# A change to a kernel

A Trainium2 kernel in raw Bass. Each change is traced through the code before it is run; then its result is given, and at the end why.

## The inputs

From the reference program:

~~~python
D_MODEL = 1024
BATCH = 1
SEQ = 256
DEPTH = 1
N_META = 16
RET_HEADS = 8
RET_QK_DIM = 128
RET_V_DIM = 128
RET_CHUNK = 128
ROPE_BASE = 10000.0
LRU_WIDTH = D_MODEL
LRU_BLOCKS = 4
LRU_BLOCK = LRU_WIDTH // LRU_BLOCKS
CONV_WIDTH = 4
LRU_C = 8.0
FFN_HIDDEN = ((8 * D_MODEL // 3 + 255) // 256) * 256
RET_QK = RET_HEADS * RET_QK_DIM
RET_V = RET_HEADS * RET_V_DIM
IN_COLS = 2 * RET_QK + 2 * RET_V + 2 * LRU_WIDTH + 2 * D_MODEL
NORM_EPS = 1e-6
CHUNK = 64
D_MIX = D_MODEL
D_MLSTM = D_MIX // 2
N_MLSTM_HEADS = 4
DH_MLSTM = D_MLSTM // N_MLSTM_HEADS
CONV_W = 4
D_GMLP = D_MIX - D_MLSTM
N_GMLP_GROUPS = 8
DG_GMLP = D_GMLP // N_GMLP_GROUPS
GMLP_BLOCK = 128
D_IN = 4 * D_MLSTM + 2 * N_MLSTM_HEADS + 2 * D_GMLP
N_EXPERT_GROUPS = 4
EXPERTS_PER_GROUP = 8
N_EXPERTS = N_EXPERT_GROUPS * EXPERTS_PER_GROUP
TOP_K = 2
D_FF_EXPERT = 512
MOE_BLOCK = 128
EPS = 1e-6
_drawn_inputs = setup_inputs
def setup_inputs(seed=0):
    out = dict(first_inputs(seed))
    for name, value in second_inputs(seed + 1).items():
        if name != "x":
            out[name + "_2"] = value
    return out
def setup_inputs(seed=0):
    import zlib
    import numpy as np
    out = dict(_drawn_inputs(seed))
    spreads = {}
    factors = {'lru_ba': 64.0,
     'lru_bx': 44.841,
     'b_igate_2': 64.0,
     'g_mlstm_out_2': 12.014,
     'g_gmlp_v_2': 49.28,
     'b_spatial_2': 64.0,
     'g_gmlp_out_2': 11.611,
     'b_router_group_2': 48.812,
     'b_router_expert_2': 24.703,
     'final_g_2': 8.382,
     'ffn_norm_w': 2.741,
     'norm2_g_2': 7.123}
    for name, (base, spread) in spreads.items():
        noise = np.random.default_rng([zlib.crc32(name.encode()), seed]).standard_normal(out[name].shape)
        drawn = base * np.exp(spread * noise) if base else spread * noise
        out[name] = __import__('jax').numpy.asarray(drawn.astype(out[name].dtype))
    for name, factor in factors.items():
        out[name] = (out[name] * factor).astype(out[name].dtype)
    return out
~~~

## The kernel

This version passes the check below. Parts that the changes do not touch are left out, as marked.

~~~python
from contextlib import ExitStack
import numpy as np
import concourse.bass as bass
from concourse import mybir
F32 = mybir.dt.float32
F32R = mybir.dt.float32r
ALU = mybir.AluOpType
ACT = mybir.ActivationFunctionType
AX = mybir.AxisListType
P = 128
D = 1024
KT = D // P
T = 256
NM = 16
TT = T + NM
# ... lines 16 to 70 left out
class Tally:
    def __init__(self, sem):
        self.sem, self.n = sem, 0
# ... lines 74 to 102 left out
def weight_chunks(io):
    w1, w2 = io["w_in"][0], io["w_in_2"][0]
    order = [8, 9, 4, 5, 0, 1, 2, 3, 6, 7, 14, 15, 10, 11]
    out = [(w1, 0, KT, 512 * c, 512) for c in order]
    out += [(io["w_branch_lru"][0], 0, KT, 512 * n, 512) for n in range(2)]
    out += [(w1, 0, KT, 512 * c, 512) for c in (12, 13)]
    out += [(io["w_branch_ret"][0], 0, KT, 512 * n, 512) for n in range(2)]
    out += [(io["w_out"][0], 0, KT, 512 * n, 512) for n in range(2)]
    for j in range(7):
        n = 512 if j < 5 else 256
        if j < 6:
            out.append((io["w_ffn_in"][0], 0, KT, 512 * j, n))
        if j:
            out.append((io["w_ffn_out"][0], 4 * (j - 1), 4 if j < 6 else 2, 0, 1024))
        if j < 6:
            out.append((io["w_ffn_in"][0], 0, KT, FH + 512 * j, n))
    out += [(w2, 0, KT, c, 512) for c in (0, 512, 2056, 2568, 1024, 1536)]
    out += [(io["w_out_2"][0], 0, KT, 512 * n, 512) for n in range(2)]
    return out
def build(nc, io, out):
    with ExitStack() as ctx:
        def sb(name, shape, dt=F32):
            return ctx.enter_context(nc.sbuf_tensor(name, shape, dt))
        def sem(name):
            return ctx.enter_context(nc.semaphore(name))
        ring = sb("ring", [P, NS, 4096])
        R = sb("R", [P, NREG, RSZ])
# ... lines 130 to 134 left out
        wif = R[:, 0, 2112:2176].rearrange("p (k n) -> p k n", k=KT)
        wr = sb("wr", [P, KT, 36])
        rb = sb("rb", [P, 36])
        bif = sb("bif", [4, 2])
        sml = R[:, 5, 2048:2176]
        psum = [ctx.enter_context(nc.psum_tensor(f"pb{i}", [P, 512], F32)) for i in range(8)]
        with ExitStack() as cut:
# ... lines 142 to 144 left out
            ah, al = sbr("ah", [P, KT, TT]), sbr("al", [P, KT, TT])
            bh, bl = sbr("bh", [P, KT, T]), sbr("bl", [P, KT, T])
            st = cut.enter_context(nc.sbuf_tensor("st", [P, 4, 512], F32))
        ext, stay = sb("ext", [P, 8192]), sb("stay", [P, 6400])
        selt, sel2 = sb("selt", [P, 2, T], F32R), sb("sel2", [P, 2, 2, T], F32R)
        fill = sb("fill", [P, 512])
        tmpb = sb("tmpb", [P, 2, 512])
        wh8, wl8 = sb("wh8", [P, KT, 8], F32R), sb("wl8", [P, KT, 8], F32R)
# ... lines 153 to 157 left out
        def reg(i, cols=None, n=None):
            v = R[:, i, :]
            return v[:, 0:cols].rearrange("p (a b) -> p a b", a=n) if n else v
        def flat(v):
            return v.rearrange("p a b -> p (a b)")
        X = reg(0, 2048, 2)
        prow = [R[:, 9, 0:128], R[:, 9, 128:256]]
        w_lru = R[:, 6:8, :].rearrange("p a b -> p (a b)")[:, 0:4096].rearrange("p (a g k n) -> p a g k n", a=2, g=4, k=2)
        XS = reg(2, 2048, 2)
        xsm = R[0:NM, 5, 0:1024]
        square = flat(st[:, 2:4, :])
        lruT = R[:, 4, 0:8 * 275].rearrange("p (a b) -> p a b", a=8)
        lin, linm = reg(5, 2048, 2), R[0:NM, 2, 0:1024]
        vm = st[0:NM, 2:4, :].rearrange("p a b -> p (a b)")
        cT, rT, iT = reg(3, 8 * TT, 8), reg(8, 8 * TT, 8), reg(9, 8 * TT, 8)
        aT, tT = reg(4, 8 * TT, 8), reg(2, 8 * TT, 8)
        dec = reg(7)[:, 0:H1 * TT].rearrange("p (a b) -> p a b", a=H1)
        kT, qT, V = reg(1, 8 * TT, 8), reg(6, 2048, 8), reg(5, 2048, 2)
        O, GR, LG, GA, GB = reg(4, 2048, 2), reg(8, 2048, 2), reg(3, 2048, 2), reg(5, 2048, 2), reg(2, 2048, 2)
        ssq = sml[:, 48:64].rearrange("p (t h) -> p t h", t=2)
        zf = iT[:, :, NM:TT]
        spl, nspl, tmp8, ttt = sml[:, 16:24], sml[:, 24:32], sml[:, 32:40], sml[:, 40:48]
        neg, tri = R[:, 8, 0:256], R[:, 8, 256:384]
        sel = R[0:4, 8, 384:896].rearrange("p (h m) -> p h m", h=4)
        gv, fg, fnw = R[:, 8, 896:1408], R[:, 9, 0:1024], R[:, 3, 0:1024]
        wsp = R[:, 1, 1024:2048].rearrange("p (g s) -> p g s", g=8)
        sq = reg(1)[:, 1024:2048].rearrange("p (a b) -> p a b", a=2)
        QK, qkT, cqT = reg(3, 2048, 2), R[:, 4, 0:8 * 259].rearrange("p (a b) -> p a b", a=8), reg(5, 2048, 8)
        VE = R[:, 6, 0:2 * 4 * 132].rearrange("p (t h d) -> p t h d", t=2, h=4)
        SO, UG = reg(7, 1024, 2), R[:, 7, 1024:2048].rearrange("p (a b) -> p a b", a=2)
        VG = reg(1, 1024, 2)
        gif = sml[:, 112:128].rearrange("p (t c) -> p t c", t=2)
        acol = sml[:, 64:80].rearrange("p (t x h) -> p t x h", t=2, x=2)
        WS = R[:, 3, 0:1024].rearrange("p (g t) -> p g t", g=8)
        Y = reg(2, 2048, 2)
# ... lines 193 to 201 stand in the diff
            v = R[0:4, 9, 1024:2048] if j < 4 else R[0:4, 6, 1056:2080]
            return v.rearrange("p (j t) -> p j t", j=4)[:, j % 4, :]
        def gates2(i):
            return tmpb[:, i - 1, :]
        def prods(i):
            return st[:, i - 1, :]
        col, cuts = {}, []
        for page, names in enumerate((ROWS1, ROWS2)):
            at = 0
            for name, n in names:
                col[name] = page * P + at
                cuts.append((name, page, at, n))
                at += n
        assert [c for c in cuts if c[1] == 0][-1][2] + cuts[len(ROWS1) - 1][3] == P
        n_page2 = at
        def pc(name, i=0):
            return par[:, col[name] + i:col[name] + i + 1]
        col["both_norms"] = P + n_page2
        g2rows = par[:, P + n_page2 + KT:P + n_page2 + 2 * KT]
# ... lines 221 to 223 left out
            return src.rearrange("(r p) -> r p", p=P)
        s_desc, s_x, s_par, s_lru, s_c, s_dec = (sem(n) for n in ("d_desc", "d_x", "d_par", "d_lru", "d_c", "d_dec"))
        s_spa, s_c2, s_c3, s_out = (sem(n) for n in ("d_spa", "d_c2", "d_c3", "d_out"))
        s_ring = [sem(f"d_ring{i}") for i in range(NS + 4)]
        s_part, s_parT, s_lpad, s_spl, s_spa_ = (sem(n) for n in ("par_turned", "par_columns", "lru_pad", "splus", "splus_act"))
        s_sq, s_nv, s_np, s_xs, s_nt, s_nh, s_nl = (sem(n) for n in (
            "squares", "mean", "rstd", "x_scaled", "x_turned", "x_hi", "x_lo"))
        s_hi, s_lo, s_mm = sem("w_hi"), sem("w_lo"), sem("w_products")
        s_ea, s_ev = sem("out_by_act"), sem("out_by_dve")
        s_lt, s_lruT, s_conv, s_gm, s_gate = (sem(n) for n in ("lin_turned", "lruT", "conv", "gate_products", "gates"))
        s_sa, s_sc, s_sqr = sem("scan_act"), sem("scan_dve"), sem("scan_sqrt")
        s_rot, s_rt, s_qk = sem("rotated"), sem("rot_turned"), sem("qkT")
        s_hs, s_hd, s_ho, s_hc = (sem(n) for n in ("head_scores", "head_decayed", "head_out", "head_copied"))
        s_zt, s_zm, s_zh, s_zl = (sem(n) for n in ("z_turned", "z_product", "z_hi", "z_lo"))
        s_on, s_op, s_og = sem("o_mean"), sem("o_rstd"), sem("o_gated")
        s_gt, s_gh, s_gl = sem("go_turned"), sem("go_hi"), sem("go_lo")
# ... lines 240 to 246 stand in the diff
        s_wt, s_ws = sem("ws_turned"), sem("ws_masked")
        s_ms, s_md, s_me, s_mo, s_my = (sem(n) for n in ("m_scores", "m_weights", "m_exp", "m_out", "m_scaled"))
        s_vs, s_vn, s_vp, s_sp, s_gy = (sem(n) for n in ("vg_squares", "vg_dve", "vg_rstd", "spatial", "gated"))
        s_y, s_yp, s_yt, s_yh, s_yl = (sem(n) for n in ("y_dve", "y_rstd", "y_turned", "y_hi", "y_lo"))
        s_one = sem("ones")
        s_lg, s_rt_d, s_rt_a, s_rk = sem("logits"), sem("route_dve"), sem("route_act"), sem("ranks")
        s_sel, s_gx, s_xga, s_xgd = sem("selected"), sem("gathered"), sem("gather_act"), sem("gather_dve")
        s_ch, s_sg, s_hp, s_htp, s_ht = (sem(n) for n in ("chunk_used", "silu", "hidden", "hid_turned", "hidT"))
        s_ypa, s_ypd, s_cb, s_sw, s_swp, s_swt = (sem(n) for n in (
            "down_act", "down_dve", "combined", "sel_weights", "sel_turned", "swT"))
        s_pg, s_rx, s_rw, s_cf = (sem(n) for n in ("weight_positions", "route_exp_in", "route_weights", "route_flag"))
        s_eid, s_ln, s_lp, s_la = sem("block_experts"), sem("last_dve"), sem("last_rstd"), sem("last_squares")
        chunks = weight_chunks(io)
        N0 = len(chunks)
        assert N0 == len(PROJ)
        pieces, PIECES = [], []
# ... lines 263 to 321 left out
        def sync(e):
            e.dma_start(ident[:, :], io["ident"]).then_inc(s_x, 16)
            e.dma_start(xm, io["meta_tokens"]).then_inc(s_x, 16)
            for t in range(2):
                e.dma_start(X[:, t, :], io["x"][0, t * P:(t + 1) * P, :]).then_inc(s_x, 16)
# ... lines 327 to 350 left out
            def experts(NQ):
# ... lines 352 to 366 left out
                for i in range(2):
                    e.wait_ge(s_ln, 7 + i)
                    e.dma_start(out[0, i * P:(i + 1) * P, :], X[:, i, :]).then_inc(s_out, 16)
# ... lines 370 to 376 left out
        def gpsimd(e):
# ... lines 378 to 381 left out
            for i in range(3):
                m = SPAN[i][1]
                e.wait_ge(s_nv, i + 1)
                power(sml[0:m, i:i + 1], m).then_inc(s_np, 1)
# ... lines 386 to 389 left out
            for dst, src in (
# ... lines 391 to 398 left out
                    (g2rows, io["norm2_g_2"].rearrange("a (p k) -> p (a k)", k=KT))):
                e.dma_start(dst, src).then_inc(s_c, 16)
            e.wait_ge(s_gm, 16)
            e.dma_start(reg(7)[:, 0:H1 * TT], io["dec"]).then_inc(s_dec, 16)
            e.wait_ge(s_on, 1)
            power(sml[:, 48:64]).then_inc(s_op, 1)
            e.wait_ge(s_nv, 4)
            power(sml[:, 1:3]).then_inc(s_np, 1)
            e.dma_start(wsp, io["w_spatial_2"][0].rearrange("g t s -> t g s")).then_inc(s_spa, 16)
            for dst, src in ((neg, io["neg"]), (tri, io["tri"]), (R[0:4, 8, 384:896], io["sel"][0:4, :]),
                             (gv, io["g_gmlp_v_2"].partition_broadcast(P)[:, 0, :]),
                             (fnw, io["final_norm_w"].rearrange("(a n) -> a n", a=1).partition_broadcast(P)[:, 0, :]),
                             (fg, io["final_g_2"].rearrange("(a n) -> a n", a=1).partition_broadcast(P)[:, 0, :])):
                e.dma_start(dst, src).then_inc(s_c2, 16)
            e.wait_ge(s_f1, 3)
            power(sml[:, 108:110]).then_inc(s_f1p, 1)
            e.wait_ge(s_f1, 6)
            power(sml[:, 1:3]).then_inc(s_f1p, 1)
            e.wait_ge(s_vn, 1)
            power(vss).then_inc(s_vp, 1)
            e.wait_ge(s_y, 3)
            power(gss).then_inc(s_yp, 1)
            e.wait_ge(s_y, 9)
            power(yss).then_inc(s_yp, 1)
            e.wait_ge(s_y, N_YN)
            e.dma_start(tab, io["place"]).then_inc(s_c3, 16)
# ... lines 425 to 433 stand in the diff
                    power(sml[:, 110 + i:111 + i]).then_inc(s_lp, 1)
            e.wait_ge(s_cf, 2)
            over = e.value_load(flag[0:1, 0:1], min_val=0, max_val=1)
            with e.If(over == 1):
                experts()
            with e.Else():
                experts()
        def tensor(e):
            def turn(o, i, n):
                return e.transpose(o, i, ident[0:n, 0:n])
            def triple(o, x, kk, a, b, h, l, start, stop):
                e.matmul(o, x[0][:, kk, a:b], l, start=start, stop=False)
                e.matmul(o, x[1][:, kk, a:b], h, start=False, stop=False)
                return e.matmul(o, x[0][:, kk, a:b], h, start=False, stop=stop)
            def banks_free(p):
                if EA[p - 2] and p > 1:
                    e.wait_ge(s_ea, EA[p - 2])
# ... lines 451 to 471 left out
            def norm_turn():
                e.wait_ge(s_xs, 3)
                for k in range(KT):
# ... lines 475 to 494 left out
            UA, UB = (ah, al), (bh, bl)
# ... lines 496 to 685 left out
            def x_turn(name, j0, banks):
                for i in (1, 2):
                    e.wait_ge(*OUT[name, i])
                turn4(banks[0], X, j0).then_inc(s_nt, 2)
                turn4(banks[1], X, j0 + 2).then_inc(s_nt, 2)
# ... lines 691 to 702 left out
            for j in range(7):
# ... lines 704 to 731 left out
                if j == 6:
                    e.wait_ge(s_lo, cs[-1] + 1)
                    for n in range(2):
# ... lines 735 to 739 left out
                        if n == 0:
                            t.then_inc(s_dn, 1)
# ... lines 742 to 748 left out
            turn4(2, X, 0).then_inc(s_nt, 2)
            turn4(6, X, 2).then_inc(s_nt, 2)
            e.wait_ge(s_h2, 4)
            turn4(5, X, 4).then_inc(s_nt, 2)
            turn4(7, X, 6).then_inc(s_nt, 2)
# ... lines 754 to 759 left out
            for i in range(2):
                for k in range(KT):
                    t = triple(psum[2][:, 8 * i:8 * i + 8], UB, k, i * P, (i + 1) * P, wh8[:, k, :], wl8[:, k, :], k == 0,
                               k == KT - 1)
# ... lines 764 to 869 left out
                    y_turn(0)
                    e.wait_ge(s_yl, 4)
            banks_free(NAMES.index("o21"))
            for q, c in enumerate(pieces_of("o21")):
                piece("o21", c, UA, False)
                if q == 2:
                    e.wait_ge(s_yl, 4)
                    x_turn("o20", 0, (2, 5))
            x_turn("o21", 4, (6, 7))
            e.wait_ge(s_nh, 28)
            e.wait_ge(s_c, 144)
            for k in range(KT):
                if k >= 4:
                    e.wait_ge(s_nl, 21 + k)
                for i in range(2):
                    t = e.matmul(psum[i][:, 0:36], xT[:, k, i * P:(i + 1) * P], wr[:, k, :], start=k == 0, stop=k == KT - 1)
            t.then_inc(s_lg, 1)
# ... lines 887 to 897 stand in the diff
                def gather(g, kk):
                    b = 2 + kk % 2 if g == 0 else 2
                    e.wait_ge(s_sel, 5 * g + 5)
                    if g == 0 and kk >= 2:
                        e.wait_ge((s_xga, s_xgd)[kk % 2], 1)
                    if g:
                        if kk % 2:
                            e.wait_ge(s_xga, 2 * g + kk // 2 + 1)
                        elif g == 1 and kk == 0:
                            e.wait_ge(s_xga, 2)
                        else:
                            e.wait_ge(s_ypd, 2 * (2 * (g - 1) + kk // 2))
# ... lines 910 to 916 stand in the diff
                    e.wait_ge(s_sw, 4 * g + 4)
                    e.wait_ge(s_hp, 2 * g + 1)
                    for c in range(2):
                        for i in range(2):
                            t = turn(psum[1][:, (2 * c + i) * P:(2 * c + i + 1) * P], SW[:, i, c * P:(c + 1) * P], P)
                    t.then_inc(s_swp, 1)
                def products(m, b):
                    p, h = m // 6, m % 6 // 2
                    g, off = p // 2, (p % 2) * P
                    w = chunk_view(m)
                    e.wait_ge(*chunk_here(m))
                    for k in range(4):
                        kk = 4 * h + k
                        e.wait_ge((s_xga, s_xgd)[kk // 2 % 2], 2 * g + kk // 4 + 1)
                        for j in range(2):
                            t = e.matmul(psum[b][64 * j:64 * j + 64, :], XG[g % 2][:, kk, off + 64 * j:off + 64 * j + 64],
                                         w[:, j, k, :], start=kk == 0, stop=kk == 7)
# ... lines 934 to 991 left out
                e.wait_ge(s_xl, 2)
# ... lines 993 to 1026 left out
        def expert_tiles():
            SW, WCOL = R[:, 3, 1536:2048].rearrange("p (i n) -> p i n", i=2), sml[:, 16:18]
            XG = [R[:, a, 0:2048].rearrange("p (k n) -> p k n", k=8) for a in (2, 5)]
            YH, YL = flat(bl)[:, 0:1024], flat(bl)[:, 1024:2048]
            HT = R[:, 3, 0:512].rearrange("p (k n) -> p k n", k=4)
            return sel2[:, :, :, :], selt[:, :, :], WCOL, XG, YH, YL, SW, tmpb[:, 0, :], HT
        def scalar(e):
            Copy = ACT.Copy
# ... lines 1035 to 1037 left out
            def hi():
# ... lines 1039 to 1047 left out
                e.activation(cut_view(wh, c), ring_view(i)[:, k:k + kn, :], Copy).then_inc(s_hi, 1)
            def two(g, dst, b, sem_in, sem_out):
                e.wait_ge(sem_in, g % 4 + 1)
                e.activation(dst, psum[b][:, :].rearrange("p (a b) -> p a b", a=2), Copy).then_inc(sem_out, 1)
            def norm_hi():
                for k in range(KT):
                    e.wait_ge(s_nt, k + 1)
                    e.activation(ah[:, k, :], psum[k][:, 0:TT], Copy, scale=pc("mix_norm_w", k)).then_inc(s_nh, 1)
            def x_hi(r, j0, b, dst, scale):
                e.wait_ge(s_nt, 8 * r + j0 + 2)
                for k in (j0, j0 + 1):
                    e.activation(dst[:, k, :], psum[b][:, (k - j0) * T:(k - j0 + 1) * T], Copy,
                                 scale=pc(scale, k)).then_inc(s_nh, 1)
# ... lines 1061 to 1064 left out
            for i in range(3):
# ... lines 1066 to 1068 left out
                total(xm if i == 0 else X[:, i - 1, :], sml[0:m, i:i + 1], m).then_inc(s_sq, 1)
# ... lines 1070 to 1072 left out
            e.activation(tmp8, tmp8, ACT.Exp, scale=-1.0).then_inc(s_spa_, 1)
            e.wait_ge(s_spl, 3)
            e.activation(tmp8, tmp8, ACT.Ln).then_inc(s_spa_, 1)
            def lin_copy(c):
                for k in range(4 * c, 4 * c + 4):
                    e.wait_ge(s_lt, k + 1)
                    e.activation(lruT[:, k, 3:275], psum[6 + k % 2][:, 0:TT], Copy).then_inc(s_lruT, 1)
# ... lines 1080 to 1083 left out
            def lin_out(c):
                e.wait_ge(s_mm, ACC[f"lru{c}", 1])
                e.activation(lin[:, 0, c * 512:(c + 1) * 512], psum[1 + 3 * c][:, :], Copy).then_inc(s_ea, 1)
            def v_out(c):
                for x, i in enumerate((1, 2, 0)):
# ... lines 1089 to 1091 left out
                    e.activation(o, psum[3 * c + x][0:m, :], Copy).then_inc(s_ea, 1)
            def rot_copy(n):
# ... lines 1094 to 1099 left out
                e.activation(dst[:, 4 * c:4 * c + 4, a0:a0 + m],
                             psum[6 + n % 2][:, 0:4 * m].rearrange("p (h t) -> p h t", h=4), Copy).then_inc(s_qk, 1)
            def head_out(h):
# ... lines 1103 to 1111 left out
                e.activation(O[:, :, h * P:(h + 1) * P], psum[b][:, 0:2 * P].rearrange("p (a b) -> p a b", a=2),
                             Copy).then_inc(s_hc, 1)
            def gate_out(name, dst, c, func, scaled=False):
                b = PROJ[NAMES.index(name)][2]
                for i in (1, 2):
                    e.wait_ge(s_mm, ACC[name, i])
                    e.activation(dst[:, i - 1, c * 512:(c + 1) * 512], psum[b[i - 1]][:, :], func,
                                 scale=sml[:, i:i + 1] if scaled else 1.0).then_inc(s_ea, 1)
# ... lines 1120 to 1155 left out
            for k in range(KT):
                e.activation(aT[:, k, :], rT[:, k, :], ACT.Exp, scale=nspl[:, k:k + 1]).then_inc(s_sa, 1)
                e.activation(tT[:, k, :], rT[:, k, :], ACT.Tanh, scale=spl[:, k:k + 1]).then_inc(s_sa, 1)
# ... lines 1159 to 1164 left out
            e.activation(flat(tT[:, 0:4, :]), flat(rT[:, 0:4, :]), ACT.Sqrt, scale=2.0).then_inc(s_sqr, 1)
# ... lines 1166 to 1170 left out
            e.activation(flat(tT[:, 4:8, :]), flat(rT[:, 4:8, :]), ACT.Sqrt, scale=2.0).then_inc(s_sqr, 1)
# ... lines 1172 to 1207 left out
            def z_hi(half):
                for g in (2 * half, 2 * half + 1):
                    e.wait_ge(s_zm, g + 1)
                    e.activation(bh[:, 2 * g:2 * g + 2, :], zf[:, 2 * g:2 * g + 2, :], Copy).then_inc(s_zh, 1)
# ... lines 1212 to 1222 left out
            for q in range(4):
                if q == 1:
                    for g in range(4):
                        two(g, bh[:, 2 * g:2 * g + 2, :], (2, 5, 6, 7)[g], s_gt, s_gh)
# ... lines 1227 to 1244 left out
            for q in range(4):
                hi()
                if q == 2:
                    x_hi(1, 0, 2, bh, "ffn_norm_w")
                    x_hi(1, 2, 5, bh, "ffn_norm_w")
            for i in (1, 2):
                e.wait_ge(*OUT["wo1", i])
                e.wait_ge(s_sq, 2 + i)
                total(X[:, i - 1, :], sml[:, i:i + 1]).then_inc(s_sq, 1)
            def hidden_hi(j):
                nk = (512 if j < 5 else 256) // P
                for i in (1, 2):
                    e.wait_ge(s_ft, 2 * j + i)
                    e.activation(ah[:, 4 * (j % 2):4 * (j % 2) + nk, (i - 1) * P:i * P],
                                 psum[1 + i][:, 0:nk * P].rearrange("p (a c) -> p a c", a=nk), Copy).then_inc(s_fh, 1)
            for j in range(7):
                n = 512 if j < 5 else 256
                if j < 6:
                    for q, _ in enumerate(pieces_of(f"g{j}")):
# ... lines 1264 to 1266 left out
                        if j == 0 and q == 0:
                            x_hi(1, 4, 6, bh, "ffn_norm_w")
                            x_hi(1, 6, 7, bh, "ffn_norm_w")
                    if j == 0:
                        e.wait_ge(s_np, 4)
                    for i in (1, 2):
# ... lines 1273 to 1275 left out
                        e.activation(gates2(i)[:, 0:n], psum[i - 1][:, 0:n], ACT.Silu, scale=sml[:, i:i + 1]).then_inc(s_ea, 1)
# ... lines 1277 to 1285 left out
            for j0, b in ((0, 2), (2, 6), (4, 5), (6, 7)):
                x_hi(2, j0, b, bh, "both_norms")
            for i in range(2):
# ... lines 1289 to 1292 left out
                total(X[:, i, :], sml[:, 108 + i:109 + i]).then_inc(s_f1a, 1)
            e.wait_ge(s_c, 144)
            e.activation(wh8[:, :, :], wif, Copy).then_inc(s_w8h, 1)
            for c in range(2):
                for q in range(4):
                    hi()
                    if c == 0 and q == 1:
                        for i in range(2):
                            e.wait_ge(s_f1, i + 1)
                            e.wait_ge(s_f1a, 2 + i)
                            total(XS[:, i, :], sml[:, 1 + i:2 + i]).then_inc(s_f1a, 1)
# ... lines 1304 to 1306 left out
                e.activation(QK[:, 0, c * 512:(c + 1) * 512], psum[3 * c][:, :], Copy, scale=sml[:, 1:2]).then_inc(s_ea, 1)
            e.wait_ge(s_gif, 1)
            for i in range(2):
                t = e.activation(sml[:, 112 + 8 * i:120 + 8 * i], psum[2][:, 8 * i:8 * i + 8], Copy, scale=sml[:, 1 + i:2 + i])
# ... lines 1311 to 1315 left out
            e.activation(rows(2), rows(2), ACT.Exp, scale=-1.0).then_inc(s_ra, 1)
# ... lines 1317 to 1322 left out
            e.activation(rows(0), rows(0), ACT.Exp, scale=-1.0).then_inc(s_ra, 1)
# ... lines 1324 to 1329 left out
            e.activation(flat(cqT), flat(cqT), ACT.Silu).then_inc(s_cs, 1)
# ... lines 1331 to 1341 left out
            for i in (1, 2):
                e.wait_ge(s_mm, ACC["vm", i])
                e.activation(VE[:, i - 1, :, 0:128], psum[i - 1][:, :].rearrange("p (h d) -> p h d", h=4),
                             Copy, scale=sml[:, i:i + 1]).then_inc(s_ea, 1)
# ... lines 1346 to 1349 left out
            def y_hi(g, j0, b):
                e.wait_ge(s_yt, g + 1)
                for j in (j0, j0 + 1):
                    s_ = pc("g_mlstm_out_2", j) if j < 4 else pc("g_gmlp_out_2", j - 4)
                    t = e.activation(ah[:, j, 0:T], psum[b][:, (j - j0) * 256:(j - j0 + 1) * 256], Copy, scale=s_)
                t.then_inc(s_yh, 1)
            y_hi(0, 4, 2)
            y_hi(1, 6, 5)
            gate_out("so", SO, 0, ACT.Sigmoid, True)
            for q in range(4):
                hi()
                if q == 1:
                    y_hi(2, 0, 6)
                    y_hi(3, 2, 7)
            for q in range(4):
                hi()
            x_hi(3, 0, 2, xT, "norm2_g_2")
            x_hi(3, 2, 5, xT, "norm2_g_2")
            for i in (1, 2):
                e.wait_ge(*OUT["o21", i])
                e.wait_ge(*((s_sq, 6) if i == 2 else (s_vs, 2)))
# ... lines 1371 to 1378 stand in the diff
            e.wait_ge(s_rx, 2)
            e.activation(c1[:, 14:16], c1[:, 14:16], ACT.Exp).then_inc(s_rt_a, 1)
            def experts(NQ):
                SEL, SELT, WCOL, XG, YH, YL, SW, HP, HT = expert_tiles()
                NG = NQ // 2
                def gather_out(g, kk):
                    e.wait_ge(s_gx, 4 * g + kk + 1)
                    if g >= 2:
                        e.wait_ge(s_ch, 12 * g - 14)
                    for k in (2 * kk, 2 * kk + 1):
                        t = e.activation(XG[g % 2][:, k, :], psum[2][:, (k % 2) * 256:(k % 2 + 1) * 256], Copy,
                                         scale=g2rows[:, k:k + 1])
                    t.then_inc(s_xga, 1)
                for p in range(NQ):
                    g = p // 2 + 1
                    more = g < NG
                    if p == 0:
                        gather_out(0, 0)
                        gather_out(0, 2)
# ... lines 1398 to 1401 left out
                    if more:
                        gather_out(g, 2 * (p % 2))
# ... lines 1404 to 1406 left out
                    for n in range(2):
                        e.wait_ge(s_ch, 6 * p + 5 + n if p == NQ - 1 else 6 * p + 6)
                        e.activation(YH[:, n * 512:(n + 1) * 512], psum[3 - n][:, :], Copy,
                                     scale=WCOL[:, p % 2:p % 2 + 1]).then_inc(s_ypa, 1)
                for i in range(2):
# ... lines 1412 to 1414 left out
                    total(X[:, i, :], sml[:, 110 + i:111 + i]).then_inc(s_la, 1)
# ... lines 1416 to 1421 left out
        def vector(e):
            mult, add, sub = ALU.mult, ALU.add, ALU.subtract
            state = [0]
            def lo():
# ... lines 1426 to 1431 left out
                e.tensor_tensor(cut_view(wl, c), ring_view(i)[:, k:k + kn, :], cut_view(wh, c), sub).then_inc(s_lo, 1)
            def two(g, dst, src, b, sem_in, sem_out):
                e.wait_ge(sem_in, g + 1)
                e.tensor_tensor(dst, psum[b][:, :].rearrange("p (a b) -> p a b", a=2), src, sub).then_inc(sem_out, 1)
            def mean(v, n):
                return e.tensor_scalar(v, v, 1.0 / n, EPS, mult, add)
            def norm_lo():
                for k in range(KT):
                    e.wait_ge(s_nh, k + 1)
                    e.scalar_tensor_tensor(al[:, k, :], psum[k][:, 0:TT], pc("mix_norm_w", k), ah[:, k, :], mult,
                                           sub).then_inc(s_nl, 1)
            def x_lo(r, j0, b, scale):
                e.wait_ge(s_nh, 8 * r + j0 + 2)
                for k in (j0, j0 + 1):
                    e.scalar_tensor_tensor(bl[:, k, :], psum[b][:, (k - j0) * T:(k - j0 + 1) * T], pc(scale, k), bh[:, k, :],
                                           mult, sub).then_inc(s_nl, 1)
            def norm_scale(i):
                m = SPAN[i][1]
                v = sml[0:m, i:i + 1]
# ... lines 1451 to 1453 left out
                return e.tensor_scalar(xsm if i == 0 else XS[:, i - 1, :], xm if i == 0 else X[:, i - 1, :], v, None, mult)
# ... lines 1455 to 1510 left out
            def rotate(n):
# ... lines 1512 to 1516 left out
                def table(a, heads):
                    return rot[0:m, i:i + 1, a:a + 64].broadcast_to([m, heads, 64])
# ... lines 1519 to 1528 left out
                e.tensor_tensor(o[:, :, 0:64], o[:, :, 0:64], w[:, :, 64:128], sub)
# ... lines 1530 to 1630 left out
            def z_lo(half):
                for g in (2 * half, 2 * half + 1):
# ... lines 1633 to 1638 left out
                    e.tensor_tensor(bl[:, j:j + 2, :], zf[:, j:j + 2, :], bh[:, j:j + 2, :], sub).then_inc(s_zl, 1)
            def o_norm(i):
                if i == 0:
                    e.wait_ge(s_hc, 24)
                    mean(sml[:, 48:64], 128).then_inc(s_on, 1)
# ... lines 1644 to 1647 left out
                e.tensor_tensor(o3, o3, ssq[:, i, :].unsqueeze(2).broadcast_to([P, 8, P]), mult).then_inc(s_og, 1)
# ... lines 1649 to 1674 left out
            for g in range(4):
                two(g, bl[:, 2 * g:2 * g + 2, :], bh[:, 2 * g:2 * g + 2, :], (2, 5, 6, 7)[g], s_gh, s_gl)
# ... lines 1677 to 1688 left out
            def residual(name, c):
                for i in (1, 2):
                    v = X[:, i - 1, c * 512:(c + 1) * 512]
# ... lines 1692 to 1696 left out
            for q in range(4):
                lo()
                if q == 2:
                    for g in range(2):
                        two(g, al[:, 2 * g:2 * g + 2, 0:T], ah[:, 2 * g:2 * g + 2, 0:T], (2, 5, 6, 7)[g], s_mh, s_ml)
            ret_branch(1)
            for q in range(4):
                lo()
                if q == 0:
                    for g in range(2, 4):
                        two(g, al[:, 2 * g:2 * g + 2, 0:T], ah[:, 2 * g:2 * g + 2, 0:T], (2, 5, 6, 7)[g], s_mh, s_ml)
# ... lines 1708 to 1714 left out
            def hidden_lo(j):
                nk = (512 if j < 5 else 256) // P
                for i in (1, 2):
                    at = (slice(None), slice(4 * (j % 2), 4 * (j % 2) + nk), slice((i - 1) * P, i * P))
                    e.wait_ge(s_fh, 2 * j + i)
                    e.tensor_tensor(al[at], psum[1 + i][:, 0:nk * P].rearrange("p (a c) -> p a c", a=nk), ah[at],
                                    sub).then_inc(s_fl, 1)
            for j in range(7):
                n = 512 if j < 5 else 256
                if j < 6:
                    for q, _ in enumerate(pieces_of(f"g{j}")):
# ... lines 1726 to 1728 left out
                        if j == 0 and q == 0:
# ... lines 1730 to 1732 left out
                            mean(sml[:, 1:3], D).then_inc(s_nv, 1)
# ... lines 1734 to 1738 left out
                if j < 6:
                    for _ in pieces_of(f"up{j}"):
                        lo()
                    for i in (1, 2):
# ... lines 1743 to 1746 left out
                        e.scalar_tensor_tensor(prods(i)[:, 0:n], psum[1 + i][:, 0:n], sml[:, i:i + 1], gates2(i)[:, 0:n], mult,
                                               mult).then_inc(s_ev, 1)
            for c in range(2):
                e.wait_ge(*((s_mm, ACC["dn5"]) if c else (s_dn, 1)))
                for i in range(2):
                    v = X[:, i, c * 512:(c + 1) * 512]
# ... lines 1753 to 1760 left out
            e.tensor_tensor(wl8[:, :, :], wif, wh8[:, :, :], sub).then_inc(s_w8l, 1)
            s1, ss = sml[:, 108:110], sml[:, 1:3]
            def scales(q):
                if q == 0:
                    e.wait_ge(s_c2, 96)
                    for i in range(2):
                        e.wait_ge(s_h2, 3 + i)
                        e.tensor_tensor(XS[:, i, :], X[:, i, :], fnw, mult).then_inc(s_f1, 1)
                    e.wait_ge(s_f1a, 2)
                    mean(s1, D).then_inc(s_f1, 1)
                if q == 2:
# ... lines 1772 to 1778 left out
                    for i in range(2):
                        e.tensor_scalar(X[:, i, :], XS[:, i, :], s1[:, i:i + 1], None, mult).then_inc(s_f1, 1)
# ... lines 1781 to 1817 left out
            e.scalar_tensor_tensor(rows(1), rows(1), 0.0, rows(2), ALU.min, sub).then_inc(s_rd, 1)
# ... lines 1819 to 1821 left out
            e.tensor_tensor(rows(5), rows(0), rows(4), sub).then_inc(s_rd, 1)
# ... lines 1823 to 1830 left out
            def ws_mask(half):
                e.wait_ge(s_wt, half + 1)
                e.tensor_tensor(WS[:, 4 * half:4 * half + 4, :], psum[6 + half][:, :].rearrange("p (g t) -> p g t", g=4),
                                tri.rearrange("p (a t) -> p a t", a=1).broadcast_to([P, 4, P]), mult).then_inc(s_ws, 1)
# ... lines 1835 to 1844 left out
            e.tensor_copy(sml[:, 64:80], psum[2][:, 0:16]).then_inc(s_rr, 1)
# ... lines 1846 to 1889 left out
            def squares(half, sums, n, at):
# ... lines 1891 to 1893 left out
                e.tensor_reduce(sums, sq.rearrange("p a (g c) -> p (a g) c", g=512 // n), AX.X, add).then_inc(s_y, 1)
                e.wait_ge(s_y, at + 2)
                mean(sums, n).then_inc(s_y, 1)
            def normed(half, sums, n):
                g_ = 512 // n
                for i in range(2):
                    v = Y[:, i, 512 * half:512 * half + 512].rearrange("p (g c) -> p g c", g=g_)
                    e.tensor_tensor(v, v, sums[:, g_ * i:g_ * i + g_].unsqueeze(2).broadcast_to([P, g_, n]),
# ... lines 1902 to 1922 left out
            def y_lo(g, j0, b):
                e.wait_ge(s_yh, g + 1)
                for j in (j0, j0 + 1):
                    s_ = pc("g_mlstm_out_2", j) if j < 4 else pc("g_gmlp_out_2", j - 4)
                    t = e.scalar_tensor_tensor(al[:, j, 0:T], psum[b][:, (j - j0) * 256:(j - j0 + 1) * 256], s_, ah[:, j, 0:T],
                                               mult, sub)
# ... lines 1929 to 1953 left out
            mean(sml[:, 1:3], D).then_inc(s_nv, 1)
            L = st[:, 1, 0:72].rearrange("p (i n) -> p i n", i=2)
            M = st[:, 0, :].rearrange("p (a i n) -> p a i n", a=8, i=2)
# ... lines 1957 to 1962 left out
            def wide(c, n):
                return c1[:, c:c + 2].unsqueeze(2).broadcast_to([P, 2, n])
# ... lines 1965 to 1967 left out
            e.scalar_tensor_tensor(L[:, 0, :], psum[0][:, 0:36], sml[:, 1:2], rb[:, :], mult, add)
            step(e.scalar_tensor_tensor(L[:, 1, :], psum[1][:, 0:36], sml[:, 2:3], rb[:, :], mult, add))
            Lg, Le = L[:, :, 0:4], L[:, :, 4:36]
            G, B4, E4, D4 = M[:, 0, :, 0:4], M[:, 0, :, 4:8], M[:, 3, :, 0:4], M[:, 3, :, 4:8]
            dg4 = desc[:, 32:36].rearrange("p (a n) -> p a n", a=1).broadcast_to([P, 2, 4])
            d32 = desc[:, 0:32].rearrange("p (a n) -> p a n", a=1).broadcast_to([P, 2, 32])
            e.memset(st[:, 1, 256:257], 0.0)
            step(e.tensor_reduce(both(0), Lg, AX.X, ALU.max))
            step(e.tensor_tensor(G, Lg, wide(0, 4), ALU.is_equal))
            e.tensor_tensor(D4, Lg, wide(0, 4), sub).then_inc(s_rx, 1)
            step(e.tensor_tensor(G, G, dg4, mult))
            step(e.tensor_reduce(both(2), G, AX.X, ALU.max))
            step(e.tensor_tensor(G, G, wide(2, 4), ALU.is_equal))
            A, OH1, OH2, CH = M[:, 2], M[:, 4], M[:, 5], M[:, 6]
            def x4(v):
                return v.rearrange("p i (g n) -> p i g n", g=4)
            step(e.tensor_scalar(B4, G, 1.0, BIG, sub, mult))
            e.tensor_tensor(x4(A)[:, 0], x4(Le)[:, 0], B4[:, 0, :].unsqueeze(2).broadcast_to([P, 4, 8]), add)
            step(e.tensor_tensor(x4(A)[:, 1], x4(Le)[:, 1], B4[:, 1, :].unsqueeze(2).broadcast_to([P, 4, 8]), add))
            def first_max(oh, c):
                step(e.tensor_reduce(both(c), A, AX.X, ALU.max))
                step(e.tensor_tensor(oh, A, wide(c, 32), ALU.is_equal))
                step(e.tensor_tensor(oh, oh, d32, mult))
                step(e.tensor_reduce(both(c + 2), oh, AX.X, ALU.max))
                step(e.tensor_tensor(oh, oh, wide(c + 2, 32), ALU.is_equal))
            first_max(OH1, 6)
            step(e.scalar_tensor_tensor(A, OH1, -BIG, A, mult, add))
            first_max(OH2, 10)
            step(e.tensor_tensor(CH, OH1, OH2, add))
            assert route.n == N_CH
            e.tensor_tensor(both(14), both(10), both(6), sub).then_inc(s_rx, 1)
            CE, CI, BH, DD = M[:, 0, 0, :], M[:, 0, 1, :], M[:, 1, 0, :], M[:, 1, 1, :]
            CMP, EX = st[:, 1, 128:256].rearrange("p (e c) -> p e c", e=32), st[:, 1, 256:288]
            RK, SUM, PV = psum[1][:, 0:64].rearrange("p (i n) -> p i n", i=2), M[:, 7], M[:, 2]
# ... lines 2002 to 2007 stand in the diff
            step(e.tensor_reduce(CE, CMP, AX.X, add))
            step(e.tensor_tensor_scan(EX[:, 1:32], ONE32[:, 0:31], CE[:, 0:31], 0.0, mult, add))
            e.tensor_tensor_scan(CI, ONE32, CE, 0.0, mult, add).then_inc(s_cf, 1)
            step(e.scalar_tensor_tensor(BH, EX, float(CAP), START, mult, add))
            e.wait_ge(s_cf, 1)
            e.tensor_scalar(flag[:, :], CI[:, 31:32], float(2 * PAIRS[1] - NFIX), None, ALU.is_gt).then_inc(s_cf, 1)
            step(e.tensor_tensor(DD, OWN, BH, mult))
            e.tensor_tensor(SUM, RK, row(BH), add)
            step(e.tensor_tensor(DD, OWN64, DD, sub))
            step(e.scalar_tensor_tensor(PV, RK, float(CAP), row(DD), ALU.is_lt, mult))
            step(e.tensor_tensor(PV, PV, SUM, add))
            OH = M[:, 4:6]
            step(e.tensor_tensor(OH, OH, PV.unsqueeze(1).broadcast_to([P, 2, 2, 32]), mult))
            step(e.tensor_reduce(c1[:, 0:4].rearrange("p (a i) -> p a i", a=2), OH, AX.X, add))
            assert route.n == N_POS
            SEL, SELT, WCOL, XG, YH, YL, SW, HP, HT = expert_tiles()
            S2 = R[:, 6, 0:256]
            pg = [sml[:, 4:8], sml[:, 24:28]]
            iota = IOTA[:, 0:256]
            def select(g):
# ... lines 2028 to 2032 left out
                for i in range(2):
                    s1 = SEL[:, g % 2, i, :]
# ... lines 2035 to 2051 left out
            def gather_out(g, kk):
                b = 3 if g == 0 else 2
                e.wait_ge(s_gx, 4 * g + kk + 1)
                if g >= 2:
                    e.wait_ge(s_ch, 12 * g - 14)
                for k in (2 * kk, 2 * kk + 1):
                    t = e.tensor_scalar(XG[g % 2][:, k, :], psum[b][:, (k % 2) * 256:(k % 2 + 1) * 256], g2rows[:, k:k + 1],
                                        None, mult)
                t.then_inc(s_xgd, 1)
            def block_experts():
                n = 40 - NFIX
                cmp = R[0:1, 9, 1024:1024 + 32 * n].rearrange("p (b e) -> p b e", b=n)
                ef = R[0:1, 6, 2088:2088 + n]
                e.tensor_tensor(cmp, c40[0:1, NFIX:40].unsqueeze(2).broadcast_to([1, n, 32]),
                                CI[0:1, :].rearrange("p (a n) -> p a n", a=1).broadcast_to([1, n, 32]),
                                ALU.is_ge).then_inc(s_eid, 1)
                e.wait_ge(s_eid, 1)
                e.tensor_reduce(ef, cmp, AX.X, add).then_inc(s_eid, 1)
                e.wait_ge(s_eid, 2)
                e.tensor_scalar(eid[:, NFIX:40], ef, float(NE - 1), None, ALU.min).then_inc(s_eid, 1)
                e.tensor_scalar(live[:, NFIX:40], ef, float(NE - 1), None, ALU.is_le).then_inc(s_eid, 1)
            select(0)
            e.wait_ge(s_rt_a, 1)
            e.tensor_reduce(both(4), E4, AX.X, add).then_inc(s_rw, 1)
            e.wait_ge(s_rt_a, 2)
            e.tensor_scalar(both(12), both(14), 1.0, None, add).then_inc(s_rw, 1)
            e.wait_ge(s_rw, 2)
            e.reciprocal(both(4), both(4)).then_inc(s_rw, 1)
            e.reciprocal(both(12), both(12)).then_inc(s_rw, 1)
            e.wait_ge(s_rw, 4)
            e.tensor_tensor(both(12), both(12), both(4), mult).then_inc(s_rw, 1)
# ... lines 2083 to 2093 stand in the diff
                    e.wait_ge(s_swp, g + 1)
                    if g:
                        e.wait_ge(s_cb, 4 * g)
                    e.tensor_reduce(WCOL, psum[1][:, :].rearrange("p (c t) -> p c t", c=2), AX.X, ALU.max)
                    e.tensor_scalar(SELT, psum[1][:, :].rearrange("p (c t) -> p c t", c=2), 0.0, None,
                                    ALU.is_gt).then_inc(s_swt, 1)
                for p in range(NQ):
                    g = p // 2 + 1
                    more = g < NG
                    if p % 2:
                        if more:
                            select_weights(g)
                        if g + 1 < NG:
                            select(g + 1)
                    e.wait_ge(s_ch, 6 * p + 4)
                    e.wait_ge(s_sg, p + 1)
                    if p:
                        e.wait_ge(s_htp, p)
                    e.tensor_tensor(HP, R[:, 3, 512:1024], psum[1][:, :], mult).then_inc(s_hp, 1)
                    e.wait_ge(s_htp, p + 1)
                    if p:
                        e.wait_ge(s_ch, 6 * p)
                    e.tensor_copy(HT, psum[3][:, :].rearrange("p (k n) -> p k n", k=4)).then_inc(s_ht, 1)
                    if more:
# ... lines 2118 to 2123 stand in the diff
                                               YH[:, n * 512:(n + 1) * 512], mult, sub).then_inc(s_ypd, 1)
                for n in range(2):
                    e.wait_ge(s_cb, 2 * NQ - 1 + n)
                    for i in range(2):
                        v = X[:, i, n * 512:(n + 1) * 512]
                        e.tensor_tensor(v, v, psum[4 + 2 * i + n][:, :], add).then_inc(s_ln, 1)
                for i in range(2):
                    e.wait_ge(s_la, i + 1)
                    mean(sml[:, 110 + i:111 + i], D).then_inc(s_ln, 1)
                for i in range(2):
                    e.wait_ge(s_lp, i + 1)
                    e.scalar_tensor_tensor(X[:, i, :], X[:, i, :], sml[:, 110 + i:111 + i], fg, mult, mult).then_inc(s_ln, 1)
            over = e.value_load(flag[0:1, 0:1], min_val=0, max_val=1)
            with e.If(over == 1):
                experts(PAIRS[0])
            with e.Else():
                experts(PAIRS[1])
# ... lines 2141 to 2166 left out
~~~

## The check

Each version is built for the chip and then run in the instruction-level simulator with its race detector on. The run must end, and the outputs must be finite and agree with the reference within bounds. A version can fail by a data race, a semaphore race, a deadlock, NaN or inf, wrong values, a read of memory that it has not written, or a refusal by the build. The simulator fills memory that was never written with NaN and refuses most reads of bytes that still belong to an earlier tile.

## Change 1, to the kernel above

~~~diff
--- before.py
+++ after.py
@@ -193,9 +193,9 @@
         yss, vss, gss = sml[:, 80:88], sml[:, 88:90], sml[:, 90:106]
         tab, c40 = R[:, 6, 1024:2048], R[0:1, 6, 2048:2088]
         xT = R[:, 3, 0:2048].rearrange("p (k t) -> p k t", k=8)
-        XN = reg(5, 2048, 2)
-        XH = flat(al)[:, 0:2048].rearrange("p (a b) -> p a b", a=2)
-        XL = flat(bh).rearrange("p (a b) -> p a b", a=2)
+        XH = flat(al)[:, 0:2048].rearrange("p (a k q) -> p a k q", a=2, k=KT)
+        XL = flat(bh).rearrange("p (a k q) -> p a k q", a=2, k=KT)
+        X8 = X.rearrange("p a (q k) -> p a k q", k=KT)
         U, ONE, OWN, OWN64, START, ONE32, IOTA, ABOVE = (tab[:, a:b] for a, b in (
             (0, 128), (128, 256), (256, 288), (288, 320), (320, 352), (352, 384), (384, 896), (896, 1024)))
         def rows(j):
@@ -240,7 +240,7 @@
         s_m, s_mt, s_mh, s_ml = sem("mixed"), sem("mixed_turned"), sem("mixed_hi"), sem("mixed_lo")
         s_ft, s_fh, s_fl, s_h2 = (sem(n) for n in ("hidden_turned", "hidden_hi", "hidden_lo", "residual"))
         s_f1, s_f1a, s_f1p = sem("final_dve"), sem("final_squares"), sem("final_rstd")
-        s_dn, s_xn, s_xl = sem("down_half"), sem("x_normed"), sem("x_normed_lo")
+        s_dn, s_xh, s_xl = sem("down_half"), sem("x_normed_hi"), sem("x_normed_lo")
         s_w8h, s_w8l, s_gif, s_gia = sem("if_hi"), sem("if_lo"), sem("if_products"), sem("if_copied")
         s_qt, s_qc, s_cq, s_cs = sem("qk_turned"), sem("qk_copied"), sem("qk_conv"), sem("qk_silu")
         s_ra, s_rd, s_rc, s_rr = sem("rows_act"), sem("rows_dve"), sem("rows_turned"), sem("rows_columns")
@@ -425,9 +425,6 @@
             e.dma_start(c40, io["blocks"]).then_inc(s_c3, 16)
             e.wait_ge(s_nv, 5)
             power(sml[:, 1:3]).then_inc(s_np, 1)
-            for i in range(2):
-                e.wait_ge(s_xn, 2 * i + 2)
-                e.tensor_tensor(XL[:, i, :], XN[:, i, :], XH[:, i, :], ALU.subtract).then_inc(s_xl, 1)
             def experts():
                 for i in range(2):
                     e.wait_ge(s_ln, 5 + i)
@@ -887,11 +884,11 @@
             CH = st[:, 0, :].rearrange("p (a i n) -> p a i n", a=8, i=2)[:, 6]
             e.wait_ge(s_rt_d, N_CH)
             e.wait_ge(s_c3, 32)
-            e.matmul(psum[1][:, 0:32], U, CH[:, 0, :], start=True, stop=True)
-            e.matmul(psum[1][:, 32:64], ONE, CH[:, 0, :], start=True, stop=False)
-            e.matmul(psum[1][:, 32:64], U, CH[:, 1, :], start=False, stop=True)
-            e.matmul(psum[1][:, 64:96], ONE, CH[:, 0, :], start=True, stop=False)
-            e.matmul(psum[1][:, 64:96], ONE, CH[:, 1, :], start=False, stop=True).then_inc(s_rk, 1)
+            e.matmul(psum[1][:, 32:96].rearrange("p (a n) -> p a n", a=2), ONE,
+                     CH[:, 0:1, :].broadcast_to([P, 2, 32]), start=True, stop=False)
+            e.matmul(psum[1][:, 32:64], U, CH[:, 1, :], start=False, stop=False)
+            e.matmul(psum[1][:, 64:96], ONE, CH[:, 1, :], start=False, stop=True)
+            e.matmul(psum[1][:, 0:32], U, CH[:, 0, :], start=True, stop=True).then_inc(s_rk, 1)
             def experts(NQ):
                 SEL, SELT, WCOL, XG, YH, YL, SW, HP, HT = expert_tiles()
                 NG = NQ // 2
@@ -910,7 +907,7 @@
                     for k in (2 * kk, 2 * kk + 1):
                         for i in range(2):
                             for x in (XL, XH):
-                                t = e.matmul(psum[b][:, (k % 2) * 256:(k % 2 + 1) * 256], x[:, i, k::KT], SEL[:, g % 2, i, :],
+                                t = e.matmul(psum[b][:, (k % 2) * 256:(k % 2 + 1) * 256], x[:, i, k, :], SEL[:, g % 2, i, :],
                                              start=i == 0 and x is XL, stop=i == 1 and x is XH)
                     t.then_inc(s_gx, 1)
                 def weights_turn(g):
@@ -1371,8 +1368,7 @@
                 total(X[:, i - 1, :], sml[:, i:i + 1]).then_inc(s_sq, 1)
             e.wait_ge(s_np, 5)
             for i in range(2):
-                e.activation(XN[:, i, :], X[:, i, :], Copy, scale=sml[:, 1 + i:2 + i]).then_inc(s_xn, 1)
-                e.activation(XH[:, i, :], X[:, i, :], Copy, scale=sml[:, 1 + i:2 + i]).then_inc(s_xn, 1)
+                e.activation(XH[:, i], X8[:, i], Copy, scale=sml[:, 1 + i:2 + i]).then_inc(s_xh, 1)
             M = st[:, 0, :].rearrange("p (a i n) -> p a i n", a=8, i=2)
             e.wait_ge(s_rx, 1)
             e.activation(M[:, 3, :, 0:4], M[:, 3, :, 4:8], ACT.Exp).then_inc(s_rt_a, 1)
@@ -2002,6 +1998,9 @@
             tot = psum[1][:, 64:96]
             def row(v):
                 return v.rearrange("p (a n) -> p a n", a=1).broadcast_to([P, 2, 32])
+            for i in range(2):
+                e.wait_ge(s_xh, i + 1)
+                e.scalar_tensor_tensor(XL[:, i], X8[:, i], sml[:, 1 + i:2 + i], XH[:, i], mult, sub).then_inc(s_xl, 1)
             e.wait_ge(s_rk, 1)
             step(e.tensor_tensor(CMP, tot.unsqueeze(2).broadcast_to([P, 32, 4]), ABOVE.rearrange("p (e c) -> p e c", e=32),
                                  ALU.is_gt))
@@ -2083,11 +2082,10 @@
             e.wait_ge(s_rw, 5)
             e.tensor_tensor(both(14), both(12), both(14), mult).then_inc(s_rw, 1)
             gather_out(0, 1)
-            gather_out(0, 3)
-            block_experts()
             select(1)
             e.wait_ge(s_rw, 6)
             select_weights(0)
+            gather_out(0, 3)
             def experts(NQ):
                 NG = NQ // 2
                 def weights_out(g):
@@ -2118,6 +2116,8 @@
                         gather_out(g, 2 * (p % 2) + 1)
                     if p % 2 == 0:
                         weights_out(p // 2)
+                    if p == 0:
+                        block_experts()
                     for n in range(2):
                         e.wait_ge(s_ypa, 2 * p + n + 1)
                         e.scalar_tensor_tensor(YL[:, n * 512:(n + 1) * 512], psum[3 - n][:, :], WCOL[:, p % 2:p % 2 + 1],
~~~

### Trace

1. The hunks, in order.
- Views: `XN` goes. `XH` and `XL` become [P, 2, 8, 128] over `al` and `bh`. `X8` is a permuted view of `X`.
- Semaphores: `s_xn` becomes `s_xh`.
- gpsimd: two subtracts into `XL` go, with their `s_xl` increments and `s_xn` waits.
- tensor: the five rank matmuls in `psum[1]` columns 0:96 become four.
- tensor gather: `x[:, i, k::KT]` becomes `x[:, i, k, :]`.
- scalar: one activation per `i` writes `XH` and increments `s_xh`.
- vector: two `scalar_tensor_tensor` write `XL` and increment `s_xl`, before the `s_rk` wait.
- vector: `gather_out(0, 3)` moves behind `select(1)` and `select_weights(0)`.
- vector: `block_experts()` moves into `experts`, at `p == 0` after `weights_out(0)`.

2. Does the new layout name the same elements? `X.rearrange("p a (q k) -> p a k q", k=KT)` puts `X[:, i, 8q+k]` at `[i, k, q]`. The old stationary operand `x[:, i, k::KT]` held columns k, k+8, ..., k+1016, which is 128 of them. For k=0 the new slice holds X columns 0, 8, ..., 1016; for k=3 it holds 3, 11, ..., 1019; for k=7 it holds 7, 15, ..., 1023. The column sets agree. `flat(al)` has 8*272 = 2176 columns and 2048 are taken; `flat(bh)` has exactly 2048. The shapes are 2*8*128 = 2048 on both sides.

3. Are the operands of the new elementwise instructions legal? The activation reads `X8[:, i]`, [P, 8, 128] with steps 1 and 8, and writes a dense [P, 8, 128]. The vector instruction takes `X8[:, i]`, the scalar `sml[:, 1+i:2+i]` and `XH[:, i]`, all in SBUF from partition 0. There is no quadrant mismatch of the kind the Trainium skill's VectorE page warns about. The arithmetic is X*rstd minus the rounded high part, which is what `XN - XH` gave.

4. Who orders the reads and writes of `XH`, `XL`, `X` and `sml[:, 1:3]`? Scalar runs `e.wait_ge(s_np, 5)`, writes `XH` and increments `s_xh` to 1, then 2. Vector waits for 1 before reading `XH[:, 0]` and for 2 before `XH[:, 1]`. The rstd that vector reads was written by gpsimd before `s_np` 5, so `s_xh` covers it transitively. Writing over `al` needs the o21 products to be finished; scalar has waited on `*OUT["o21", i]` for both i. `bh` was read by projections that tensor issued before o21, and the Trainium skill's TensorE page says matmuls complete in program order. The old writer of `bh` hung off the same scalar point. Vector's final `X` update follows its own `s_xh` waits, so scalar's reads of `X` are over by then.

5. Does `s_xl` still reach what tensor wants? Tensor keeps `e.wait_ge(s_xl, 2)`, and vector increments twice. The only printed users of `s_xn` were the removed lines.

6. Could the new vector waits close a cycle? Vector waits on `s_xh`; scalar needs `s_np` 5; gpsimd needs `s_nv` 5, which vector increments at `mean(sml[:, 1:3], D).then_inc(s_nv, 1)`, well before. Scalar issues the `XH` writes before it waits on `s_rx`. Nothing there depends on `s_rk` or on a later vector instruction, so no cycle forms.

7. The rank matmuls deserve the written bits by hand. Wanted: 0:32 = U·CH0, 32:64 = ONE·CH0 + U·CH1, 64:96 = ONE·(CH0+CH1).
- First, `start=True` clears the bank's bits and writes ONE·CH0 in 32:64 and again in 64:96, through a step-0 read of `CH[:, 0:1, :]`. Output and moving operand both have 64 columns, within one bank.
- Second, without start, 32:64 has its bits set, so U·CH1 is added.
- Third, 64:96 has its bits set, so ONE·CH1 is added.
- Fourth, `start=True` on 0:32 clears all the bits but no data, and writes U·CH0. No add into the other columns follows.

All three results are right. Had the fourth come between the first and the third, a sum would have been lost; it does not.

8. Columns 32:64 see `start=False, stop=False` last, and no stop names them. Does a later read suffer? The Trainium skill's PSUM page says `last_mm` behaves as 0x0 and that a synchronised read in the middle of a group is allowed. The stop on 64:96 falls in the same bank and in the group opened over 32:96. A stricter builder or simulator check on stops cannot be excluded from these lines; it stays a small risk.

9. `then_inc(s_rk, 1)` is on the last issued matmul, and in-order completion makes it cover all four. Vector's reads of the logits in `psum[1]` still precede the overwrite, through `e.wait_ge(s_rt_d, N_CH)`.

10. The moved `gather_out(0, 3)`: tensor's gather(0,3) uses bank 3 and waits for `s_xgd` 1, given by `gather_out(0, 1)`, which still comes first. Products with h=0 need `s_xgd` 1, while h=1 reaches kk=6 and needs 2. Vector must therefore pass `select(1)` and `select_weights(0)` without needing those products. `s_rw` 6 comes from vector itself. The printed consumer `weights_turn(0)` waits on `s_sw` 4 and `s_hp` 1, both downstream. The bodies of `select` and `select_weights` are left out; the buffer `SEL[:, g % 2]` of g=1 is fresh, so no print suggests a wait on a later product.

11. Is bank 3 safe while it is evacuated later? Its next printed contents, the hidden transposes read into `HT`, need `s_hp` 1. Vector issues `HP` after this `gather_out` and after `e.wait_ge(s_ch, 4)`, itself behind products that waited for `s_xgd` 2. The later group's kk=1 gather goes to bank 2. This closes.

12. `block_experts` at p=0: do its inputs survive? It reads `CI`, in `st[:, 0, 32:64]`, and `c40`. Printed writes between the old and new place go to SEL, SW, XG, HP, HT, WCOL and SELT, none in `st[:, 0]`; `total` uses `st[:, 2:4]` and runs at the end. Its scratch, `R[0:1, 9, 1024:...]` and `R[0:1, 6, 2088:...]`, misses `fg` in 0:1024 and `S2` in 0:256. `NQ` loops start at p=0 in both branches, so it runs once and `s_eid` ends at 4 either way.

13. Could a consumer of `eid` need it before the end of p=0? Only entries NFIX:40 are written here. `CE` counts the thresholds passed, and the overflow test compares with `2 * PAIRS[1] - NFIX`. That fits one fixed block for each of the 32 experts and 8 spare ones, so dynamic entries would serve pairs from about 16 on. At p=0 vector needs `s_ch` 4, then the transposes and `s_swp` 1, all from fixed chunks. The sync lines that wait on `s_eid` are left out; a wait placed before the first chunks would hang, but nothing printed shows one.

14. Weighing: no certain fault was found. The riskiest new access is vector's read of `XH` and write of `XL`, closed by `e.wait_ge(s_xh, i + 1)`. Left over are the unseen `s_eid` wait and the unstopped columns 32:64. The forecast is a pass.

Verdict before the run: it passes the check (chance of passing: 82 in 100).

### Result

The version failed with a data race.

~~~text
RaceCondition: Single-core race (core 0)
READ(st) without proper synchronization with prior op WRITE(selt) which is DVE instruction #619, but this READ is only synchronized with DVE instructions through #614.
Prior Instruction I-6542 : DVE TensorScalarPtr out=[dt.float32r@selt_set:[[512, 128], [1, 512]]] in=[dt.float32@pb1_set:[[512, 128], [1, 512]], 0] op0=AluOpType.is_gt reverse0=False op1=AluOpType.bypass reverse1=False apply_transpose=False is_tensor_scalar_addr=False is_scalar_tensor_tensor=False is_tensor_tensor_scan=False negate_second_output=False  update:S[swT]++1
Current Instruction I-6543 : DVE TensorTensor out=[dt.float32@R_set+20824:[[22000, 1], [1, 1152]]] in=[dt.float32@R_set+15252:[[22000, 1], [1, 36], [0, 32]], dt.float32@st_set+32:[[2048, 1], [0, 36], [1, 32]]] op=AluOpType.is_ge  update:S[block_experts]++1
~~~

## Trying a fix

I-6542, DVE #619, is the `SELT` write in `weights_out(0)`: `selt_set`, 512 columns. I-6543 is `block_experts`' first compare; its input `st_set+32` is `CI`. It is synchronized only through #614. A READ(st) clashing with a WRITE(selt) means shared bytes: `st` lives in the `cut` stack and `selt` is allocated later, so `selt` likely reuses columns 0:512, the bytes of `st[:, 0, :]`. Step 12 took different names for different memory. The change put `block_experts()` after `weights_out(0)`, so the mask overwrites `CI` first. A wait on `s_swt` would order the pair but still read the mask. The read must finish before the write. Calling `block_experts()` just before `weights_out(0)` keeps it late, and its `s_eid` waits finish the read. No other printed moved vector line reads `st`.

~~~diff
--- before.py
+++ after.py
@@ -2115,8 +2115,8 @@
                     if more:
                         gather_out(g, 2 * (p % 2) + 1)
+                    if p == 0:
+                        block_experts()
                     if p % 2 == 0:
                         weights_out(p // 2)
-                    if p == 0:
-                        block_experts()
                     for n in range(2):
                         e.wait_ge(s_ypa, 2 * p + n + 1)
~~~

`e.wait_ge(s_eid, 1)` now proves the read of `CI` complete before `SELT` is written, and `CI` still holds its counts. The swap adds no wait, and vector already reached this point in the failed run. The compare's 1152 outputs give 36 dynamic blocks, so `NFIX` is 4 and `eid` is wanted from pair 2 on. A left-out user of the scratch in `R`, or an early wait on `s_eid`, could still fail it; both look unlikely. Chance of passing: 85 in 100.

The patched version passed the check.

The run confirms that reading `CI` before `weights_out(0)` clears the reported race and that the outputs agree with the reference; the patched version was not run on a chip. It cures the fault: no wait is added, and the compare meets the counts again. It gives up only the place after `weights_out(0)`; the rest of the move stays. The message shows that `selt` and `st` share bytes; the exact address of `selt` remains an inference, since allocation lines are left out, and the rank matmuls and the `XL` hunk were not tested alone.

## Why change 1 failed

The rule comes from the message: a read needs synchronisation with the prior write of its bytes, even on one engine and under another tensor's name. When the bytes have a new owner, the read must also come first, since a wait alone would leave `CI` destroyed. Before the change `block_experts()` stood ahead of `experts`, hence ahead of any `weights_out`, and that order protected `CI`.

A chip would be harmed: `CI` holds a 0/1 mask by then, and the Trainium skill's VectorE page adds that an unwaited read may be partly stale. Likely `ef` becomes 32, so `live` is 0 for the entries `NFIX:40` (not run).

The trace in hindsight. Step 12 had the right place and the right columns, `st[:, 0, 32:64]`, and closed wrongly: it listed SELT among the intervening writes and said "none in `st[:, 0]`", comparing tensor names, not addresses. `selt` is allocated after the `with ExitStack() as cut:` block that holds `st` has closed, and a tensor is deallocated when its context exits. The sizes of `selt`, `sel2` and `fill`, 512 + 1024 + 512, against the 4 * 512 of `st` should have raised the question of overlap.

Step 12 also never asked for a semaphore between `SELT` and the next vector instruction. Step 13 guessed 32 fixed blocks and 8 spare ones; `NFIX` is 4, so the computed entries start at block 4, not near pair 16. Step 14 ranks the `XL` access as riskiest, while the moved `CI` read was. The unseen `s_eid` wait and the missing stop on columns 32:64, left open in step 14, stand unchanged in the patched version, which passes.

To carry over. When a change moves a reader later past other writes, compare those writes by address, not by name, where tensors come from a closed allocation scope; a value kept in such space must be read, and that read finished, before the new owner's first write to its bytes.
